# A change to a kernel

A Trainium2 kernel in Tile. Each change is traced through the code before it is run; then its result is given, and at the end why.

## The inputs

From the reference program:

~~~python
D_MODEL = 1024
BATCH = 1
SEQ = 512
DEPTH = 1
DEC_BATCH = 1
DEC_SEQ = 512
PAST_LEN = 128
PLE_DIM = 256
M_HEADS = 4
M_QK = 128
M_V = 256
M_CHUNK = 64
M_CONV = 5
A_HEADS = 8
A_NOPE = 128
A_ROPE = 64
A_V = 128
Q_LORA = 256
KV_LORA = 256
ROPE_THETA = 10000.0
Q_BLOCK = 128
D_FF = -(-(8 * D_MODEL) // (3 * 256)) * 256
EPS = 1e-6
M_QK_W = 2 * M_HEADS * M_QK
M_V_W = M_HEADS * M_V
M_GATE_W = 4 * M_HEADS
MERGE_W = 2 * D_MODEL
IN_SIZES = (M_QK_W, M_V_W, M_V_W, M_GATE_W, Q_LORA, KV_LORA, A_ROPE, MERGE_W)
IN_W = M_QK_W + 2 * M_V_W + M_GATE_W + Q_LORA + KV_LORA + A_ROPE + MERGE_W
kernel_name = "hybrid_mlstm_mla_encoder"
_drawn_inputs = setup_inputs
def setup_inputs(seed: int = 0) -> dict:
    key = jax.random.key(seed)
    ks = jax.random.split(key, 32)
    def nrm(k, shape, scale):
        return jax.random.normal(k, shape, jnp.float32) * scale
    def gain(k, shape):
        return 1.0 + 0.05 * jax.random.normal(k, shape, jnp.float32)
    i_bias = nrm(ks[10], (DEPTH, 2 * M_HEADS), 0.1)
    f_bias = 3.0 + nrm(ks[11], (DEPTH, 2 * M_HEADS), 0.5)
    return {
        "x_prompt": nrm(ks[0], (BATCH, SEQ, D_MODEL), 1.0),
        "x_sample": nrm(ks[1], (DEC_BATCH, DEC_SEQ, D_MODEL), 1.0),
        "p_prompt": nrm(ks[2], (DEPTH, BATCH, SEQ, PLE_DIM), 1.0),
        "p_sample": nrm(ks[3], (DEPTH, DEC_BATCH, DEC_SEQ, PLE_DIM), 1.0),
        "g_mix": gain(ks[4], (DEPTH, D_MODEL)),
        "w_in": nrm(ks[5], (DEPTH, D_MODEL, IN_W), D_MODEL ** -0.5),
        "b_gate": jnp.concatenate([i_bias, f_bias], axis=-1),
        "conv_w": nrm(ks[6], (DEPTH, M_CONV, M_QK_W), M_CONV ** -0.5),
        "g_mhead": gain(ks[7], (DEPTH, M_V_W)),
        "w_mo": nrm(ks[8], (DEPTH, M_V_W, D_MODEL), M_V_W ** -0.5),
        "g_q": gain(ks[9], (DEPTH, Q_LORA)),
        "w_uq": nrm(ks[12], (DEPTH, Q_LORA, A_HEADS * (A_NOPE + A_ROPE)), Q_LORA ** -0.5),
        "g_kv": gain(ks[13], (DEPTH, KV_LORA)),
        "w_ukv": nrm(ks[14], (DEPTH, KV_LORA, A_HEADS * (A_NOPE + A_V)), KV_LORA ** -0.5),
        "w_ao": nrm(ks[15], (DEPTH, A_HEADS * A_V, D_MODEL), (A_HEADS * A_V) ** -0.5),
        "w_out": nrm(ks[16], (DEPTH, D_MODEL, D_MODEL), D_MODEL ** -0.5),
        "g_ffn": gain(ks[17], (DEPTH, D_MODEL)),
        "w_gate": nrm(ks[18], (DEPTH, D_MODEL, D_FF), D_MODEL ** -0.5),
        "w_up": nrm(ks[19], (DEPTH, D_MODEL, D_FF), D_MODEL ** -0.5),
        "w_down": nrm(ks[20], (DEPTH, D_FF, D_MODEL), D_FF ** -0.5),
        "w_ple": nrm(ks[21], (DEPTH, PLE_DIM, D_MODEL), PLE_DIM ** -0.5),
        "w_ple_gate": nrm(ks[22], (DEPTH, D_MODEL, D_MODEL), D_MODEL ** -0.5),
        "g_final": gain(ks[23], (D_MODEL,)),
    }
def setup_inputs(seed=0):
    import zlib
    import numpy as np
    out = dict(_drawn_inputs(seed))
    spreads = {}
    factors = {'g_mhead': 17.293, 'g_q': 8.0, 'g_kv': 8.0, 'g_ffn': 6.006}
    for name, (base, spread) in spreads.items():
        noise = np.random.default_rng([zlib.crc32(name.encode()), seed]).standard_normal(out[name].shape)
        drawn = base * np.exp(spread * noise) if base else spread * noise
        out[name] = __import__('jax').numpy.asarray(drawn.astype(out[name].dtype))
    for name, factor in factors.items():
        out[name] = (out[name] * factor).astype(out[name].dtype)
    return out
~~~

## The kernel

This version passes the check below. Parts that the changes do not touch are left out, as marked.

~~~python
from contextlib import ExitStack
import concourse.bass as bass
import concourse.tile as tile
from concourse import mybir
from concourse._compat import with_exitstack
F32 = mybir.dt.float32
F32R = mybir.dt.float32r
I32 = mybir.dt.int32
AF = mybir.ActivationFunctionType
ALU = mybir.AluOpType
PSUM = bass.MemoryType.PSUM
DRAM = bass.MemoryType.DRAM
P = 128
T = 512
NB = T // P
G = 2
# ... lines 17 to 19 left out
AH = 8
# ... lines 21 to 54 left out
def encoder_kernel(ctx: ExitStack, tc: tile.TileContext, a):
# ... lines 56 to 69 left out
    V, S, E, GP = (Engine(e) for e in (nc.vector, nc.scalar, nc.tensor, nc.gpsimd))
    cp = ctx.enter_context(tc.tile_pool(name="const", bufs=1))
    sm = ctx.enter_context(tc.tile_pool(name="sm", bufs=1))
    dr = ctx.enter_context(tc.tile_pool(name="dr", bufs=1, space=DRAM))
# ... lines 74 to 86 left out
    WP = Slots("WP", wst=2, whi=2, wlo=2)
# ... lines 88 to 114 left out
    GP.tensor_copy(out=onesr, in_=one.to_broadcast([P, P]))
    ones = onesr.bitcast(F32)
    first = cp.tile([P, 1], F32, name="first")
    S.activation(out=first, in_=one, func=AF.Copy, scale=one)
    rcol = [cp.tile([P, 2 * NB], F32, name=f"rcol{g}") for g in range(G)]
    hg = cp.tile([P, 8], F32, name="hg")
    V.tensor_scalar(out=hg, in0=cols[:, 24:32], scalar1=0.5, scalar2=None, op0=ALU.mult)
    def lo_of(out, src, hi, e=V):
        e.tensor_tensor(out=out, in0=src, in1=hi.bitcast(F32), op=ALU.subtract)
    def split(src, sl, tag, n, e=V):
        hi = sl(tag, n + "h", F32R)
        S.copy(hi, src)
        lo = sl(tag, n + "l", F32R)
        lo_of(lo, src, hi, e)
        return hi, lo
    def weight(src):
        n = src.shape[-1]
        st = WP("wst", "wst", F32, (P, 1024))
        nc.sync.dma_start(st[:, :n], src)
        hi = WP("whi", "whi", F32R, (P, 1024))
        S.copy(hi[:, :n], st[:, :n])
        lo = WP("wlo", "wlo", F32R, (P, 1024))
        lo_of(lo[:, :n], st[:, :n], hi[:, :n])
        return hi, lo
    last_mm = [None]
    def proj1(w, x, nk=KD, off=0, bn="mm", tok=slice(0, T), mid=None):
        whi, wlo = w
        bk = bank(bn)[:, tok]
# ... lines 143 to 158 left out
        V.tensor_scalar(out=v, in0=src, scalar1=scale, scalar2=EPS, op0=ALU.mult, op1=ALU.add)
        sh = tl("ri", I32)
        V.tensor_scalar(out=sh, in0=v.bitcast(I32), scalar1=1, scalar2=None, op0=ALU.logical_shift_right)
        y0 = tl("ry", I32) if w == 8 else sh
        V.tensor_scalar(out=y0, in0=sh, scalar1=-1, scalar2=MAGIC, op0=ALU.mult, op1=ALU.add)
        y = y0.bitcast(F32)
        t = tl("rt")
        V.tensor_tensor(out=t, in0=y, in1=y, op=ALU.mult)
        V.tensor_tensor(out=t, in0=t, in1=v, op=ALU.mult)
        t2 = tl("ru")
        V.scalar_tensor_tensor(out=t2, in0=t, scalar=-10.0 / 3, in1=t, op0=ALU.add, op1=ALU.mult)
        y1 = tl("rx") if w == 8 else y
        V.scalar_tensor_tensor(out=y1, in0=t2, scalar=5.0, in1=y, op0=ALU.add, op1=ALU.mult)
        t = tl("rt")
        V.tensor_tensor(out=t, in0=y1, in1=y1, op=ALU.mult)
        V.scalar_tensor_tensor(out=t, in0=t, scalar=-27.0 / 1024, in1=v, op0=ALU.mult, op1=ALU.mult)
        y2 = tl("rw") if w == 8 else t2
        V.scalar_tensor_tensor(out=y2, in0=t, scalar=0.5625, in1=y1, op0=ALU.add, op1=ALU.mult)
# ... lines 177 to 186 left out
        V.tensor_copy(out=rh, in_=r)
        rl = sm.tile([P, 8], F32, name=nm("rl"), tag="rl", bufs=2)[:, 0 : 2 * nb]
        V.tensor_tensor(out=rl, in0=r, in1=rh.bitcast(F32), op=ALU.subtract)
# ... lines 190 to 218 left out
        def add(self, src, keep=False, tok=slice(0, T)):
# ... lines 220 to 228 left out
        hi = sl(tag, n + "h", F32R)
        S.activation(out=hi, in_=src, func=AF.Copy, scale=gcol)
        lo = sl(tag, n + "l", F32R)
        V.scalar_tensor_tensor(out=lo, in0=src, scalar=gcol, in1=hi.bitcast(F32), op0=ALU.mult, op1=ALU.subtract)
        return hi, lo
    LAT = Slots("LAT", "right", raw=8)
    H = Slots("H", h=32, rs=2)
# ... lines 236 to 249 left out
    def raw(bk, sl=LAT):
# ... lines 251 to 256 left out
    wst, wq = (WP("wst", "wst", F32, (P, 1024)) for _ in range(2))
    half = [slice(0, T), slice(T, 2 * T)]
# ... lines 259 to 269 left out
    for _ in range(WARM):
# ... lines 271 to 274 left out
        (hi, lo), c, st_ = parts[i], half[n], (wst, wq)[i]
        S.copy(hi[:, c], st_[:, c])
        lo_of(lo[:, c], st_[:, c], hi[:, c])
    def slices(bks, g, i, *ks):
        for k in ks:
# ... lines 280 to 284 left out
            E.matmul(bk, wlo[:, c], hi, start=False, stop=k == KD - 1)
# ... lines 286 to 322 left out
    def hproj(w, g, out, bk=None):
        V.tensor_tensor(out=out, in0=rs1[g], in1=proj1(w, h[g]) if bk is None else bk, op=ALU.mult)
        return out
    gsd = [dr.tile([64, T], F32, name=f"gsd{g}") for g in range(G)]
    rid = [dr.tile([16, T], F32, name=f"rid{i}") for i in range(2)]
    lfd = dr.tile([16, T], F32, name="lfd")
    for g in range(G):
        s = EV("ch", "gsb")
        V.tensor_tensor(out=s, in0=early["gate", g], in1=rs1[g], op=ALU.mult)
        S.activation(out=s, in_=s, func=AF.Identity, bias=col("b_gate"))
# ... lines 333 to 336 left out
        nc.sync.dma_start(gsd[g], s[0:64])
# ... lines 338 to 345 left out
    GP.memset(aug, 0.0)
    GP.memset(aug[:, 0, :, 0:1], 1.0)
    masks = []
    for d in range(2):
        m = MC.pool.tile([P, P], F32, name=f"mask{d}")
        nc.sync.dma_start(m, a["mask"][d])
        masks.append(m)
    def row(n):
# ... lines 354 to 358 left out
    V.scalar_tensor_tensor(out=u, in0=lf, scalar=-1.0, in1=lf, op0=ALU.mult, op1=ALU.min)
    S.activation(out=u, in_=u, func=AF.Exp)
    V.tensor_scalar(out=z, in0=u, scalar1=2.0, scalar2=None, op0=ALU.add)
    V.reciprocal(out=z, in_=z)
    V.tensor_tensor(out=z, in0=u, in1=z, op=ALU.mult)
    V.tensor_tensor(out=u, in0=z, in1=z, op=ALU.mult)
    V.tensor_scalar(out=q, in0=u, scalar1=1.0 / 17, scalar2=None, op0=ALU.mult)
    for n in (15, 13, 11, 9, 7, 5, 3):
        V.scalar_tensor_tensor(out=q, in0=q, scalar=1.0 / n, in1=u, op0=ALU.add, op1=ALU.mult)
    V.scalar_tensor_tensor(out=q, in0=q, scalar=1.0, in1=z, op0=ALU.add, op1=ALU.mult)
    V.tensor_scalar(out=lf, in0=lf, scalar1=0.0, scalar2=None, op0=ALU.min)
    V.scalar_tensor_tensor(out=lf, in0=q, scalar=-2.0, in1=lf, op0=ALU.mult, op1=ALU.add)
    nc.sync.dma_start(lfd.rearrange("r (c t) -> (r c) t", c=8), lf)
    ri_n = row("rin")
    rf_n = row("rfn")
    for t, r in ((ri_n, rid[0]), (rf_n, lfd)):
        GP.memset(t, 0.0)
# ... lines 376 to 378 left out
        V.tensor_copy(out=dst[0:32], in_=src[0:32])
        V.tensor_copy(out=dst[32:64], in_=src[32:64, ::-1])
    ri = row("ri")
    rf = row("rf")
    flip(rf, rf_n)
    flip(ri, ri_n)
    b = row("b")
    rmask = row("rm")
    GP.memset(rmask, 1.0)
    GP.memset(rmask.rearrange("p (a b) -> p a b", a=NB)[:, :, 0:1], 0.0)
    V.tensor_tensor_scan(out=b, data0=rmask, data1=rf, initial=0.0, op0=ALU.mult, op1=ALU.add)
    A = [row(f"A{d}") for d in range(NB)]
    V.tensor_tensor(out=A[0], in0=ri, in1=b, op=ALU.subtract)
    M = row("M")
    mprev = sm.tile([64, 4], F32, name="mprev")
    GP.memset(mprev, 0.0)
    for i in range(NB):
        c = slice(i * P, (i + 1) * P)
# ... lines 397 to 402 left out
    for d in range(1, NB):
        GP.tensor_copy(out=A[d][:, (NB - d) * P : T], in_=A[0][:, (NB - d) * P : T])
# ... lines 405 to 413 left out
    em = row("em")
    V.tensor_tensor(out=em, in0=b, in1=M, op=ALU.add)
    S.activation(out=em, in_=em, func=AF.Exp, scale=-1.0)
    V.tensor_scalar(out=M, in0=M, scalar1=-1.0, scalar2=None, op0=ALU.mult)
    Mn = row("Mn")
    flip(Mn, M)
    nc.sync.dma_start(nmd, Mn)
    for d in range(NB + 1):
        src = A[d] if d < NB else em
        fl = row("fl")
        flip(fl, src)
        tp = bank("tpc")
        for j in range(NB):
            E.transpose(tp[:, j * 64 : (j + 1) * 64], fl[:, j * P : (j + 1) * P], ident[0:64, 0:64])
# ... lines 428 to 430 left out
    M1 = Slots("M1", qk=8, tr=4, to=4, va=4, S=8)
    R.close()
    M2 = Slots("M2", w=1, ph=2, pl=2, hm=2)
    hzd = [[dr.tile([P, T], F32, name=f"hzd{g}_{c}") for c in range(8)] for g in range(G)]
    mst = [None] * MH
    def mlstm_proj(hd):
        qk = [[None, None] for _ in range(G)]
        for qi, nme in enumerate(["q", "k"]):
            w = w8(f"{nme}{hd}")
            ch = 4 * qi + hd
            for g in range(G):
# ... lines 442 to 453 left out
                qk[g][qi] = split(acc, M1, "qk", nme)
        va = []
        wv = [w8(f"v{2 * hd + c}") for c in range(2)]
        for g in range(G):
            v2 = [M1("va", "va", F32R, (P, NB, 258)) for _ in range(2)]
            for i in range(2):
                GP.tensor_copy(out=v2[i][:, :, 256:258], in_=aug[:, i])
            bks = [bank(), bank()]
            for i in range(NB):
                out = bks[i // 2][:, 256 * (i % 2) : 256 * (i % 2) + 256]
                tb = slice(i * P, (i + 1) * P)
                for k in range(KD):
                    whi, wlo = wv[k // 4]
                    n = slice(256 * (k % 4), 256 * (k % 4) + 256)
                    hi, lo = h[g][k]
                    E.matmul(out, hi[:, tb], whi[:, n], start=k == 0, stop=False)
                    E.matmul(out, lo[:, tb], whi[:, n], start=False, stop=False)
                    E.matmul(out, hi[:, tb], wlo[:, n], start=False, stop=k == KD - 1)
            for i in range(NB):
# ... lines 473 to 476 left out
                V.scalar_tensor_tensor(
                    out=lo_, in0=src, scalar=sc, in1=hi_.bitcast(F32), op0=ALU.mult, op1=ALU.subtract
                )
            va.append(v2)
        sts = []
        for g in range(G):
            (qh, ql), (kh, kl) = qk[g]
            st = []
            for j in range(NB):
                c = slice(j * P, (j + 1) * P)
                bk = bank("sT")
                E.matmul(bk, kh[:, c], qh, start=True, stop=False)
                E.matmul(bk, kh[:, c], ql, start=False, stop=False)
                E.matmul(bk, kl[:, c], qh, start=False, stop=True)
                s = M1("S", "st")
                S.activation(out=s, in_=bk, func=AF.Copy, scale=0.25 * P**-0.5)
                st.append(s)
            sts.append(st)
        to = [[None] * 2 for _ in range(G)]
        for c in range(2):
            w = w8(f"o{2 * hd + c}")
            for g in range(G):
                to[g][c] = hproj(w, g, M1("to", "to"))
                S.activation(out=to[g][c], in_=to[g][c], func=AF.Tanh, scale=0.5)
                hc = hg[:, 2 * hd + c : 2 * hd + c + 1]
                S.activation(out=to[g][c], in_=to[g][c], func=AF.Identity, scale=hc, bias=hc)
        mst[hd] = (sts, va, to)
    def mlstm_chain(hd, g):
        sts, va, to = mst[hd]
        st = sts[g]
# ... lines 507 to 510 left out
        for d in range(2):
# ... lines 512 to 515 left out
            GP.tensor_tensor(
# ... lines 517 to 523 left out
            for j in range(NB):
# ... lines 525 to 534 left out
                cc = slice(offs[j] * P, (offs[j] + len(blocks)) * P)
                V.tensor_tensor(out=w[:, cc], in0=w[:, cc], in1=st[j][:, lo_i * P : hi_i * P], op=ALU.mult)
            S.copy(phi, w)
            lo_of(plo, w, phi)
            for i in range(NB):
# ... lines 540 to 542 left out
                for j in js:
                    n = offs[j] + (i - j if d == 0 else i)
                    pc = slice(n * P, (n + 1) * P)
# ... lines 546 to 548 left out
                for n, (l, r) in enumerate(terms):
                    E.matmul(bk, l, r, start=n == 0, stop=n == len(terms) - 1)
# ... lines 551 to 565 left out
        rs = rsqrt(ssq, NB, 1.0 / 256)
        for i in range(NB):
            V.tensor_scalar(out=hm[:, i, :], in0=hm[:, i, :], scalar1=rs[:, i : i + 1], scalar2=None, op0=ALU.mult)
        for c in range(2):
            tp = bank("ht")
            for i in range(NB):
                E.transpose(tp[:, i * P : (i + 1) * P], hm[:, i, c * P : (c + 1) * P], ident)
            zt = EV("ch", "hz")
            V.tensor_tensor(out=zt, in0=to[g][c], in1=tp, op=ALU.mult)
            nc.sync.dma_start(hzd[g][2 * hd + c], zt)
    def lat_norms():
        pairs = [(n, gn, g) for n, gn in (("ckv", "g_kv"), ("cq", "g_q")) for g in range(G)]
        pc = bank("ssc")
        for j, (n, gn, g) in enumerate(pairs):
            sq = [M1("tr", "sq") for _ in range(2)]
            for i in range(2):
                S.activation(out=sq[i], in_=early[f"{n}{i}", g], func=AF.Square)
            GP.tensor_tensor(out=sq[0], in0=sq[0], in1=sq[1], op=ALU.add)
            sumsq(pc[:, 8 * j : 8 * j + 8], sq[:1])
        ro = sm.tile([P, 32], F32, name="ro")
        for j, (n, gn, g) in enumerate(pairs):
            c = slice(8 * j, 8 * j + 8)
# ... lines 588 to 590 left out
        for j, (n, gn, g) in enumerate(pairs):
            c = slice(8 * j, 8 * j + 8)
            V.scalar_tensor_tensor(
                out=r[:, c], in0=r[:, c], scalar=SCALE if n == "cq" else 1.0, in1=rcol[g], op0=ALU.mult, op1=ALU.mult
            )
            bc = spread(r[:, c], lambda: M1("tr", "diag", F32R))
            for i in range(2):
                t = early[f"{n}{i}", g]
                V.scalar_tensor_tensor(out=t, in0=t, scalar=col(gn, i), in1=bc, op0=ALU.mult, op1=ALU.mult)
    mlstm_proj(0)
    for hd in range(MH):
        for g in range(G):
            if (hd, g) == LATN:
                lat_norms()
            mlstm_chain(hd, g)
        if hd < MH - 1:
            mlstm_proj(hd + 1)
    tmd = [[dr.tile([P, T], F32, name=f"tmd{g}_{c}") for c in range(KD)] for g in range(G)]
    tad = [[dr.tile([P, T], F32, name=f"tad{g}_{c}") for c in range(KD)] for g in range(G)]
    def merge_gate(name, dst, c):
        w = w8(f"{name}{c}")
        for g in range(G):
            t = hproj(w, g, EV("bk", "tg"))
            S.activation(out=t, in_=t, func=AF.Tanh, scale=0.5)
            nc.sync.dma_start(dst[g][c], t)
    bulk = [(n, d, c) for c in range(KD) for n, d in (("gm", tmd), ("ga", tad))]
    for _ in range(BULK[0]):
        merge_gate(*bulk.pop(0))
    M2.close()
    M1.close()
    MC.close()
    banks("P2", dict(pj=2, sc=3, tp=2, av=1), pj="mm pj", sc="sc", tp="pt", av="av")
# ... lines 623 to 644 stand in the diff
    ozd = [[dr.tile([P, T], F32, name=f"ozd{g}_{c}") for c in range(AH)] for g in range(G)]
    rsd = [[dr.tile([NB, P], F32, name=f"rsd{g}_{c}") for c in range(AH)] for g in range(G)]
    cos = Q.pool.tile([P, T], F32, name="cos")
    nc.sync.dma_start(cos, a["cos"])
    sin = Q.pool.tile([P, T], F32, name="sin")
    nc.sync.dma_start(sin, a["sin"])
    def rope_steps(t, s, nblk):
        n = 32 * nblk
        for i in range(nblk):
            f, o = slice(32 * i, 32 * i + 32), slice(32 * (i ^ 1), 32 * (i ^ 1) + 32)
# ... lines 655 to 686 stand in the diff
        rsteps[m, g] = rope_steps(t, AX("rt", "rs"), 4)
    def rot(m, g, n):
        for _ in range(n):
            next(rsteps[m, g])
    def rot_hi(m, g):
        t = rots[m, g]
        qst[m, g] = st = [Q("qst", "qs", F32R) for _ in range(2)]
        for i in range(2):
            f = slice(64 * i, 64 * i + 64)
            S.copy(st[i][f], t[f])
    def rot_lo(m, g):
        t, st = rots[m, g], qst[m, g]
        for i in range(2):
            f, o = slice(64 * i, 64 * i + 64), slice(64 - 64 * i, 128 - 64 * i)
            V.tensor_tensor(out=st[i][o], in0=t[f], in1=st[i][f].bitcast(F32), op=ALU.subtract)
    def proj_hi(to, u, n, off):
        hd, g = halves_[u]
        bk = proj1(was[hd], lat[n][g], 2, off, "pj")
        hi = Q("qkv", "qh", F32R)
        S.copy(hi, bk)
        to[u] = (hi, Q("qkv", "ql", F32R), bk)
    def proj_lo(to, u):
        hi, lo, bk = to[u]
        lo_of(lo, bk, hi)
    def v_load(u):
        hd, g = halves_[u]
        vt = vts[u] = Q("vt", "avt")
        c = hd % 4 * P
        nc.sync.dma_start(vt.rearrange("p (a b) -> p a b", a=NB), vd[g][hd // 4].rearrange("a p c -> p a c")[:, :, c : c + P])
    def score(u, i):
        hd, g = halves_[u]
# ... lines 718 to 724 left out
        x, c, q2 = att[u], slice(i * P, (i + 1) * P), qst[hd // 2, g][hd % 2]
        bk = x["bk"][i] = bank("sc")
        E.matmul(bk, qn[u][0][:, c], kn[u][0], start=True, stop=False)
        E.matmul(bk, qn[u][0][:, c], kn[u][1], start=False, stop=False)
        E.matmul(bk, q2[:, c], kst[g][0], start=False, stop=False)
        E.matmul(bk, q2[:, c], kst[g][1], start=False, stop=False)
        E.matmul(bk, qn[u][1][:, c], kn[u][0], start=False, stop=True)
        V.tensor_reduce(out=x["mx"][:, i : i + 1], in_=bk, axis=mybir.AxisListType.X, op=ALU.max, negate=True)
    def expo(u, i):
        x = att[u]
        p = x["p"][i] = Q("p", "p")
# ... lines 736 to 738 left out
    def turn(u, i):
        x = att[u]
        if i == 0:
            x["ph"] = Q("ph", "aph", F32R, (P, NB, T))
            x["pl"] = Q("pl", "apl", F32R, (P, NB, T))
        tp = bank("pt")
        for j in range(NB):
            E.transpose(tp[:, j * P : (j + 1) * P], x["p"][i][:, j * P : (j + 1) * P], ident)
        x["tp"][i] = tp.rearrange("p (a b) -> p a b", a=NB)
        S.copy(x["ph"][:, :, i * P : (i + 1) * P], x["tp"][i])
    def turn_lo(u, i):
        x, c = att[u], slice(i * P, (i + 1) * P)
        lo_of(x["pl"][:, :, c], x["tp"][i], x["ph"][:, :, c])
    def sums_row(u):
        hd, g = halves_[u]
        x = att[u]
        tp = bank("pt")
        E.transpose(tp[0:NB, 0:P], x["rc"], ident)
        rb = x["rb"] = Q("rb", "rb")
        S.copy(rb[0:NB, 0:P], tp[0:NB, 0:P])
        GP.dma_start(rsd[g][hd], rb[0:NB, 0:P])
        GP.dma_start(rb, rsd[g][hd].rearrange("a p -> (a p)")[None, :].to_broadcast([P, T]))
    def weigh(u):
        x, (vh, vl) = att[u], vn[u]
        ob = x["ob"] = bank("av")
        for j in range(NB):
            c = slice(j * P, (j + 1) * P)
            E.matmul(ob, vh[:, c], x["ph"][:, j], start=j == 0, stop=False)
            E.matmul(ob, vl[:, c], x["ph"][:, j], start=False, stop=False)
        for j in range(NB):
            E.matmul(ob, vh[:, j * P : (j + 1) * P], x["pl"][:, j], start=False, stop=j == NB - 1)
    def weighed(u):
        hd, g = halves_[u]
        x = att[u]
        o = EV("ch", "oz")
        S.copy(o, x["ob"])
        GP.tensor_tensor(out=o, in0=o, in1=x["rb"], op=ALU.mult)
        nc.sync.dma_start(ozd[g][hd], o)
    def load(src, sl=EV, tag="bk", n="ld"):
# ... lines 778 to 781 left out
    NAMES = ("P1", "P2", "P7", "P6", "P5", "Q4", "P3")
    def op(name, n, dt):
        return (H if name in ("P1", "P2", "P7", "P6") else late["OP"])("h", n, dt)
    class Ops:
        def __init__(self, raw, tmp, sums):
            self.raw, self.tmp, self.sums = raw, tmp, sums
# ... lines 788 to 792 left out
        def part(self, name, k):
            if name in ("P1", "P2", "P3"):
                return self.get({"P1": "a", "P2": "c", "P3": "d"}[name], k)
            add = self.sums(name).tensor_tensor
            if name == "P7":
                t = self.t[k] = self.tmp() or self.get("b", k)
                add(out=t, in0=self.get("b", k), in1=self.get("d", k), op=ALU.subtract)
            elif name == "P6":
                t = self.t[k]
                add(out=t, in0=t, in1=self.get("a", k), op=ALU.subtract)
            elif name == "P5":
                t = self.get("a", k)
                add(out=t, in0=t, in1=self.get("b", k), op=ALU.subtract)
            elif k in self.t:
                t = self.t[k]
                add(out=t, in0=t, in1=self.get("c", k), op=ALU.add)
            else:
                t = self.get("c", k)
                add(out=t, in0=t, in1=self.get("a", k), op=ALU.subtract)
                add(out=t, in0=t, in1=self.get("d", k), op=ALU.subtract)
            return t
        def need(self, name, ks=range(4)):
            x = self.x.setdefault(name, [])
            for k in ks:
                if len(x) == k:
                    src = self.part(name, k)
                    hi = op(name, "xh", F32R)
                    S.copy(hi, src)
                    lo = op(name, "xl", F32R)
                    lo_of(lo, src, hi)
                    x.append((hi, lo))
    wpn, wsn = [0], [0]
    def wpair():
        sl, tag = ((WP, "whi"), (WP, "wlo"), (WX, "wp"), (WP, "whi"), (WP, "wlo"))[wpn[0] % 5]
        wpn[0] += 1
        return sl(tag, "wp", F32R, (P, 1024))
    def wsplit(src):
        n, t = src.shape[-1], wpair()
        hi, lo = t[:, 0:n], t[:, n : 2 * n]
        S.copy(hi, src)
        lo_of(lo, src, hi)
        return hi, lo
    class Seven:
        def __init__(self, srcs, kh, ops, out, adds=None):
            n = kh * P
            self.adds = adds or GP
            st = []
            for sl, src in zip((WP, WX) if wsn[0] % 4 < 2 else (WX, WP), srcs):
                t = sl("wst", "wst", F32, (P, 1024))
                S.dma_start(t[:, : 2 * n], src)
                st += [t[:, 0:n], t[:, n : 2 * n]]
            wsn[0] += 1
            self.st, self.n, self.kh, self.ops, self.out = st, n, kh, ops, out
            self.bk, self.w = {}, {}
        def weights(self, name):
            n, (a11, a12, a21, a22) = self.n, self.st
            if name == "P1":
                src = a11
            elif name == "P2":
                src = a12
            elif name == "P7":
# ... lines 854 to 856 left out
            elif name == "P6":
# ... lines 858 to 867 left out
        def product(self, name):
            if name == "P6" and "P7" not in self.w:
                self.w["P7"] = self.weights("P7")
            if name not in self.w:
                self.w[name] = self.weights(name)
            whi, wlo = self.w[name]
            b, first = {"P1": ("b1", 1), "P6": ("b1", 0), "P5": ("b1", 0), "P3": ("b1", 0), "P2": ("b0", 1),
                        "P7": ("b2", 1), "Q4": ("b2", 0)}[name]
# ... lines 876 to 879 left out
            for k in range(self.kh):
                c = slice(k * P, (k + 1) * P)
                hi, lo = self.ops.x[name][k]
                E.matmul(bk, whi[:, c], hi, start=bool(first) and k == 0, stop=False, **sk)
                E.matmul(bk, whi[:, c], lo, start=False, stop=False, **sk)
                E.matmul(bk, wlo[:, c], hi, start=False, stop=k == self.kh - 1, **sk)
            self.out(name, self.bk)
    def chain(quads, head=False, look=4):
        order = [(0, n) for n in ("P1", "P2", "P7")]
        if head:
            order = [(0, "P1"), (0, "P2"), (1, "P1"), (1, "P2"), (0, "P7"), (0, "P6"), (0, "P5"), (0, "Q4"), (1, "P7"), (0, "P3")]
        full = ("P6", "+P1", "P5", "+P2", "Q4", "+P7", "P3")
        ends = {
            len(quads) - 3: ("P6", "+P1", "P5", "+P2", "Q4", "P3"),
            len(quads) - 2: ("P6", "P7", "P5", "+P1", "Q4", "P3"),
            len(quads) - 1: ("P6", "P7", "P5", "P2", "Q4", "P3"),
        }
        for i in range(1 if head else 0, len(quads)):
            for n in ends.get(i, full):
                if n[0] != "+":
                    order.append((i, n))
                elif i + 1 < len(quads):
                    order.append((i + 1, n[1:]))
# ... lines 903 to 906 left out
        for at, (q, n) in enumerate(order):
            for i, m in order[at : at + look + 1]:
                quads[i][0].need(m)
            for i, _ in order[at : at + 2]:
                make(i)
            made[q].product(n)
    def outputs(put):
        keep = {}
        def out(name, bk):
            if name in ("P1", "P6", "P5"):
                t = late["OP"]("ev", "u")
                S.copy(t, bk["b1"])
                keep[name] = t
            if name in ("P2", "P5", "Q4"):
                t = keep[{"P2": "P1", "P5": "P5", "Q4": "P6"}[name]]
                b = bk["b0" if name == "P2" else "b2"]
                V.tensor_tensor(out=t, in0=b, in1=t, op=ALU.add if name == "P2" else ALU.subtract)
                put({"P2": (0, 0), "P5": (1, 1), "Q4": (1, 0)}[name], t)
            if name == "P3":
                put((0, 1), bk["b1"])
        return out
    evn = [0]
    def ev4(n):
        evn[0] += 1
        return EV(("ch", "bk")[evn[0] % 2], n)
    def load4(src):
        t = ev4("ld")
        nc.sync.dma_start(t, src)
        return t
    stage = [(H, "rs"), (H, "rs"), (EV, "bk"), (EV, "bk")]
    raws = [0]
    def hraw(g, k):
        raws[0] += 1
        return load(hzd[g][k], *stage[raws[0] % 4])
    hops = Ops(hraw, None, lambda n: V if n == "P7" else GP)
    hops.tmp = lambda: None
    z1d = [[dr.tile([P, T], F32, name=f"z1d{g}_{c}") for c in range(KD)] for g in range(G)]
    def put_z(c):
        def put(at, t):
            cc, g = c + 4 * at[0], at[1]
            m = load4(tmd[g][cc])
            V.scalar_tensor_tensor(out=m, in0=m, scalar=1.0, in1=t, op0=ALU.add, op1=ALU.mult)
            nc.sync.dma_start(z1d[g][cc], m)
        return put
    def pair(kind, c, ops, put):
# ... lines 952 to 994 stand in the diff
            expo(u, 1)
# ... lines 996 to 1001 stand in the diff
        if now:
            vn[u] = [Q("qkv", n, F32R) for n in ("vh", "vl")]
            S.copy(vn[u][0], vts[u])
# ... lines 1005 to 1030 stand in the diff
        if now:
            turn(u, 0)
            turn_lo(u, 0)
            score(u, 2)
# ... lines 1035 to 1048 stand in the diff
            proj_lo(qn, u + 1)
        if now:
# ... lines 1051 to 1066 stand in the diff
    assert not bulk
    Q.close()
    late["OP"] = Slots("OP", h=24, sg=4, ev=8)
    yr = [[None] * KD for _ in range(G)]
    banks("PF", dict(b0=2, b1=3, b2=2, sp=1), b0="b0", b1="b1", b2="b2", sp="sp")
    def put_y(c):
        def put(at, t):
            cc, g = c + 4 * at[0], at[1]
            z = load4(z1d[g][cc])
            y = load(tad[g][cc], late["OP"] if c == 0 else X2, "sg" if c == 0 else "x")
            V.scalar_tensor_tensor(out=y, in0=y, scalar=1.0, in1=t, op0=ALU.add, op1=ALU.mult)
            V.tensor_tensor(out=y, in0=y, in1=z, op=ALU.add)
            yr[g][cc] = y
        return put
    oops = Ops(lambda g, k: load(ozd[g][k], X2, "x"), lambda: late["OP"]("ev", "t"), lambda n: V)
    chain(
        [pair("mo", c, hops, put_z(c)) for c in range(4)] + [pair("ao", c, oops, put_y(c)) for c in range(4)],
    )
    y = [[None] * KD for _ in range(G)]
    for g in range(G):
        for k in (0, 4, 1, 5, 2, 6, 3, 7):
            t = yr[g][k]
            hi = H("h", "yh", F32R)
            S.activation(out=hi, in_=t, func=AF.Copy, scale=0.5)
            lo = H("h", "yl", F32R)
            V.scalar_tensor_tensor(out=lo, in0=t, scalar=0.5, in1=hi.bitcast(F32), op0=ALU.mult, op1=ALU.subtract)
            y[g][k] = (hi, lo)
    OP = late["OP"]
    banks("P3", dict(mm=5, tp=1, bc=2), mm="mm", tp="ssc", bc="rbc")
# ... lines 1096 to 1099 left out
    x2 = [[None] * KD for _ in range(G)]
    ss = [SumSq(sl, "tr") for _ in range(G)]
    pc, r2, rs2 = {}, {}, {}
    def sums(g, b0=0, nb=NB):
# ... lines 1104 to 1109 left out
        V.scalar_tensor_tensor(out=t, in0=x2[g][k], scalar=col("g_ffn", k), in1=rs2[g], op0=ALU.mult, op1=ALU.mult)
# ... lines 1111 to 1115 left out
        bk = proj1(w, y[g], mid=mid)
        x = load(a[f"x{g}"][c], X2, "x", "x2")
        V.tensor_tensor(out=x, in0=x, in1=bk, op=ALU.add)
# ... lines 1119 to 1124 left out
    for c in range(KD):
        nxt = w8(f"out{c + 1}") if c < KD - 1 else None
        pinned[0] = c == KD - 1
        out_proj(1, c, w, {0: lambda: sums(0), 1: lambda: spread2(0)}.get(c))
# ... lines 1129 to 1131 left out
        if 2 <= c < 6:
            h2.need("P1", [c - 2])
            h2.need("P2", [c - 2])
        if c == 3:
            pp = [[split(load(a[f"p{g}"][k], OP, "ev"), OP, "h", "pl") for k in range(2)] for g in range(G)]
        if c == 5:
            st = [load(a["wple"][i // 2][:, i % 2 * T : i % 2 * T + T], OP, "ev") for i in range(4)]
            wpn[0] = 2
            wple.append(wsplit(st[0]))
    emd = [[dr.tile([P, T], F32, name=f"emd{g}_{c}") for c in range(KD)] for g in range(G)]
# ... lines 1142 to 1147 left out
    def emb(n):
        for _ in range(n):
            c, g = todo.pop(0)
            while len(wple) < min(4, c // 2 + 2):
                i = len(wple)
                wple.append(wsplit(st[i]))
            t = em_tile()
            S.copy(t, proj1(wple[c // 2], pp[g], 2, (c % 2) * 256))
            nc.sync.dma_start(emd[g][c], t)
    emb(2)
    sums(1)
# ... lines 1159 to 1169 left out
    for n in ("P7", "P6", "P3", "P5", "Q4"):
# ... lines 1171 to 1174 left out
    def sg_tile():
        sl_, tag = ((H, "rs"), (OP, "sg"), (EV, "ch"), (OP, "sg"), (EV, "bk"))[sgn[0] % 5]
        sgn[0] += 1
        return sl_(tag, "sg")
    def gate_up(f1, f2):
        sg, ac = {}, {}
        g_ = V if f2 == NF - 1 else GP
        def gate(at, t):
            sg[at] = sg_tile()
            S.activation(out=sg[at], in_=t, func=AF.Silu)
        def up(at, t):
            e = V if at == (0, 1) else g_
            e.tensor_tensor(out=sg[at], in0=sg[at], in1=t, op=ALU.mult)
            ac[at] = sg[at]
            if len(ac) == 4:
                a_, b_, c_, d_ = (ac[x] for x in ((0, 0), (0, 1), (1, 0), (1, 1)))
                t1, t3, t2, t4 = (OP("ev", "t") for _ in range(4))
                g_.tensor_tensor(out=t1, in0=a_, in1=b_, op=ALU.subtract)
                g_.tensor_tensor(out=t3, in0=b_, in1=d_, op=ALU.subtract)
                g_.tensor_tensor(out=t2, in0=t3, in1=a_, op=ALU.subtract)
                g_.tensor_tensor(out=t4, in0=t2, in1=c_, op=ALU.add)
                for n, t_ in zip(NAMES, (a_, c_, t3, t2, t1, t4, d_)):
                    actd[f1, n] = dr.tile([P, T], F32, name=nm("actd"))
                    (GP if f2 == NF - 1 else nc.sync).dma_start(actd[f1, n], t_)
        def make(kind, put):
            e = V if f1 == 0 or f2 == NF - 1 else GP
            return h2, lambda: Seven([a["w8"][W8[f"{kind}{f}"]] for f in (f1, f2)], 4, h2, outputs(put), e)
        return [make("fg", gate), make("fu", up)]
    class Loaded:
        def __init__(self, f0, nk):
            self.f0, self.nk, self.x = f0, nk, {}
        def need(self, name):
            if name not in self.x:
                self.x[name] = []
                for j in range(self.nk):
                    src = load(actd[self.f0 + j, name], OP, "ev")
                    hi = op(name, "xh", F32R)
                    S.copy(hi, src)
                    lo = op(name, "xl", F32R)
                    lo_of(lo, src, hi)
                    self.x[name].append((hi, lo))
    def add_to(c1, c2):
        def put(to, b, op=ALU.add):
            V.tensor_tensor(out=to, in0=to, in1=b, op=op)
        def out(name, bk):
            if name == "P1":
                put(x2[0][c1], bk["b1"])
            elif name == "P2":
                put(x2[0][c1], bk["b0"])
            elif name == "P6":
                put(x2[0][c2], bk["b1"], ALU.subtract)
            elif name == "P5":
                put(x2[1][c2], bk["b1"], ALU.subtract)
# ... lines 1228 to 1233 left out
    def down(pi, f0, nk):
        ld = Loaded(f0, nk)
        return [
            (
                ld,
                lambda c=c: Seven(
                    [a[f"wd{pi}"][c], a[f"wd{pi}"][c + 1]], nk, ld, add_to(c, c + 1), V if c in (0, KD - 2) else GP
# ... lines 1241 to 1255 left out
    x3 = [[None] * KD for _ in range(G)]
    for c in range(KD):
        for g in range(G):
            x3[g][c] = split(x2[g][c], H, "h", "x")
    ss = [SumSq(sl, "h") for _ in range(G)]
    def halves(c):
        st = (WP, WX)[c % 2]("wst", "wst", F32, (P, 1024))
        nc.sync.dma_start(st, a["w8"][W8[f"pg{c}"]])
        return [wsplit(st[:, j * T : (j + 1) * T]) for j in range(2)]
    def proj2(ws, x, tok=slice(0, T), mid=None):
        bk = bank()[:, tok]
        for k in range(KD):
            if mid and k == 6:
                mid()
            whi, wlo = ws[k // 4]
            c = slice(k % 4 * P, k % 4 * P + P)
            hi, lo = (v[:, tok] for v in x[k])
            E.matmul(bk, whi[:, c], hi, start=k == 0, stop=False)
            E.matmul(bk, whi[:, c], lo, start=False, stop=False)
            E.matmul(bk, wlo[:, c], hi, start=False, stop=k == KD - 1)
        return bk
    def embed(c, g, bk, tok=slice(0, T), bp=None, keep=False):
        bp = load(emd[g][c], OP, "h") if bp is None else bp
        t, x = sl("h", "pt")[:, tok], x2[g][c][:, tok]
        S.activation(out=t, in_=bk, func=AF.Tanh, scale=0.5)
        V.scalar_tensor_tensor(out=t, in0=t, scalar=1.0, in1=bp[:, tok], op0=ALU.add, op1=ALU.mult)
        V.scalar_tensor_tensor(out=x, in0=t, scalar=0.5, in1=x, op0=ALU.mult, op1=ALU.add)
        ss[g].add(x2[g][c], keep, tok)
    def finish(g, cs, b0=0, nb=NB):
        tok, n = slice(b0 * P, (b0 + nb) * P), nb * P
# ... lines 1286 to 1298 left out
    def scaled(g, cs, b0, nb):
        n = nb * P
        xg = WP("wst", "xg", F32, (P, 1024))[:, 0 : len(cs) * n]
# ... lines 1302 to 1307 left out
    def last_out(g, cs, xg, b0, nb):
        n, k = nb * P, len(cs)
        tok = slice(b0 * P, b0 * P + n)
        x3_ = xg.rearrange("p (c t) -> p c t", c=k)
        V.tensor_tensor(out=x3_, in0=x3_, in1=rs2[g][:, None, :].to_broadcast([P, k, n]), op=ALU.mult)
# ... lines 1313 to 1324 left out
    for s, c in enumerate(cs):
        nxt = halves(c + 1)
        bk = proj2(w, x3[1], mid=(lambda: sums(0)) if s == 0 else (lambda: spread3(0)) if s == 1 else None)
# ... lines 1328 to 1337 left out
    toks = [slice(0, T // 2), slice(T // 2, T)]
    H0 = NB // 2
    bk = [proj2(ws[0], x3[1], toks[0])]
    embed(*last)
    finish(0, [4, 5])
    bk.append(proj2(ws[1], x3[1], toks[0]))
    embed(KD - 2, 1, bk[0], toks[0], bps[0])
    finish(0, [6])
    bk.append(proj2(ws[0], x3[1], toks[1]))
    embed(KD - 1, 1, bk[1], toks[0], bps[1])
    finish(0, [7])
    sums(1, 0, H0)
    inv(1, H0)
    bk.append(proj2(ws[1], x3[1], toks[1]))
# ... lines 1352 to 1357 left out
    sums(1, H0, H0)
# ... lines 1359 to 1368 left out
    H.close()
    EV.close()
    WP.close()
# ... lines 1372 to 1379 left out
def _layout(inputs):
# ... lines 1381 to 1395 left out
    for hd in range(MH):
# ... lines 1397 to 1401 left out
    for hd in range(MH):
# ... lines 1403 to 1409 left out
    wv = np.concatenate([i["w_ukv"][0][:, 256 * hd + 128 : 256 * hd + 256] for hd in range(AH)], axis=1)
    wv = wv.reshape(2, P, 2, T).transpose(2, 1, 0, 3).reshape(2, P, 2 * T)
    wa = np.zeros((AH, P, 768), f)
    for hd in range(AH):
# ... lines 1414 to 1457 left out
~~~

## The check

Each version is built for the chip and then run in the instruction-level simulator with its race detector on. The run must end, and the outputs must be finite and agree with the reference within bounds. A version can fail by a data race, a semaphore race, a deadlock, NaN or inf, wrong values, a read of memory that it has not written, or a refusal by the build. The simulator fills memory that was never written with NaN and refuses most reads of bytes that still belong to an earlier tile. Tile gives a tile its slot at its first write; tiles of one tag take their slots in the order in which the code first writes them, while other ready work may be reordered; a deadlock over slots is found when the kernel is built.

## Change 1, to the kernel above

~~~diff
--- before.py
+++ after.py
@@ -623,22 +623,24 @@
     Q = Slots("Q", vt=2, rb=1, qkv=12, qst=4, p=3, ph=1, pl=1)
     QL = Slots("QL", lat=16)
     lat = {}
-    for n in ("ckv", "cq"):
+    for n in ("cq", "ckv"):
         lat[n] = [[split(early[f"{n}{i}", g], QL, "lat", n) for i in range(2)] for g in range(G)]
     LAT.close()
     AX = Slots("AX", "right", rt=4)
     vd = [[dr.tile([NB, P, T], F32, name=f"vd{g}{i}") for i in range(2)] for g in range(G)]
-    for half in range(2):
-        whi, wlo = weight(a["wv"][half])
+    def v_proj(half):
+        st = WP("wst", "wst", F32, (P, 1024))
+        nc.sync.dma_start(st, a["wv"][half])
+        w = [split(st[:, k * T : (k + 1) * T], H, "h", "wv") for k in range(2)]
         for g in range(G):
             for i in range(NB):
                 bk = bank()
                 for k in range(2):
-                    n = slice(T * k, T * k + T)
+                    whi, wlo = w[k]
                     hi, lo = (x[:, i * P : (i + 1) * P] for x in lat["ckv"][g][k])
-                    E.matmul(bk, hi, whi[:, n], start=k == 0, stop=False)
-                    E.matmul(bk, lo, whi[:, n], start=False, stop=False)
-                    E.matmul(bk, hi, wlo[:, n], start=False, stop=k == 1)
+                    E.matmul(bk, hi, whi, start=k == 0, stop=False)
+                    E.matmul(bk, lo, whi, start=False, stop=False)
+                    E.matmul(bk, hi, wlo, start=False, stop=k == 1)
                 t = EV(("ch", "bk")[i % 2], "av")
                 S.copy(t, bk)
                 nc.sync.dma_start(vd[g][half][i], t)
@@ -655,32 +657,23 @@
             yield V.tensor_tensor(out=s[o], in0=t[f], in1=sin[f], op=ALU.mult)
         yield V.tensor_tensor(out=t[0:n], in0=t[0:n], in1=cos[0:n], op=ALU.mult)
         yield V.tensor_tensor(out=t[0:n], in0=t[0:n], in1=s[0:n], op=ALU.add)
-    kst = []
-    for g in range(G):
-        gs = AX("rt", "gs")
-        nc.sync.dma_start(gs[0:64], gsd[g])
-        for _ in rope_steps(gs, AX("rt", "rs"), 2):
-            pass
-        kh = Q.pool.tile([P, T], F32R, name=f"kh{g}")
-        kl = Q.pool.tile([P, T], F32R, name=f"kl{g}")
-        for o in (0, 64):
-            S.copy(kh[o : o + 64], gs[0:64])
-        for o in (0, 64):
-            V.tensor_tensor(out=kl[o : o + 64], in0=gs[0:64], in1=kh[0:64].bitcast(F32), op=ALU.subtract)
-        kst.append((kh, kl))
     halves_ = [(hd, g) for hd in range(AH) for g in range(G)]
     NU = len(halves_)
     was, wload, qn, kn, vn, vts, rots, rsteps, qst, att = ({} for _ in range(10))
     def wa_load(hd):
         wload[hd] = WP("wst", "wst", F32, (P, 1024))
         nc.sync.dma_start(wload[hd][:, 0:768], a["wa"][hd])
-    def wa_split(hd):
-        w = was[hd] = [WP(n, n, F32R, (P, 1024)) for n in ("whi", "wlo")]
-        st = wload[hd]
-        for c in (slice(256, 768), slice(0, 256)):
-            if c.start == 256 or hd in (0, 1, 3, 5):
-                S.copy(w[0][:, c], st[:, c])
-                lo_of(w[1][:, c], st[:, c], w[0][:, c])
+    QK, RO = slice(256, 768), slice(0, 256)
+    def wa_hi(hd, c):
+        if hd not in was:
+            was[hd] = [WP(n, n, F32R, (P, 1024)) for n in ("whi", "wlo")]
+        S.copy(was[hd][0][:, c], wload[hd][:, c])
+    def wa_lo(hd, c):
+        hi, lo = was[hd]
+        lo_of(lo[:, c], wload[hd][:, c], hi[:, c])
+    def wa_split(hd, c):
+        wa_hi(hd, c)
+        wa_lo(hd, c)
     def rot_proj(m, g):
         t = rots[m, g] = AX("rt", "rp")
         S.copy(t, proj1(was[max(2 * m - 1, 0)], lat["cq"][g], 2, 0, "pj"))
@@ -952,43 +945,83 @@
         e = V if (kind, c) in (("mo", 3), ("ao", 0)) else GP
         srcs = [a["w8"][W8[f"{kind}{i}"]] for i in (c, c + 4)]
         return ops, lambda: Seven(srcs, 4, ops, outputs(put), e)
-    for hd in range(2):
-        wa_load(hd)
-        wa_split(hd)
-    v_load(0)
+    wa_load(0)
+    wa_split(0, RO)
+    wa_split(0, QK)
     for g in range(G):
         rot_proj(0, g)
+    for to, n, off in ((kn, "ckv", 512), (qn, "cq", 256)):
+        proj_hi(to, 0, n, off)
+        proj_lo(to, 0)
+    for g in range(G):
         rot(0, g, 6)
         rot_hi(0, g)
         rot_lo(0, g)
-    for to, n, off in ((kn, "ckv", 512), (qn, "cq", 256)):
-        proj_hi(to, 0, n, off)
-        proj_lo(to, 0)
-    rot_proj(1, 0)
+    kst = []
+    for g in range(G):
+        gs = AX("rt", "gs")
+        nc.sync.dma_start(gs[0:64], gsd[g])
+        for _ in rope_steps(gs, AX("rt", "rs"), 2):
+            pass
+        kh = Q.pool.tile([P, T], F32R, name=f"kh{g}")
+        kl = Q.pool.tile([P, T], F32R, name=f"kl{g}")
+        for o in (0, 64):
+            S.copy(kh[o : o + 64], gs[0:64])
+        for o in (0, 64):
+            V.tensor_tensor(out=kl[o : o + 64], in0=gs[0:64], in1=kh[0:64].bitcast(F32), op=ALU.subtract)
+        kst.append((kh, kl))
+    v_proj(0)
+    wa_load(1)
+    v_proj(1)
+    v_load(0)
+    hlo = {}
     def hop_load(k):
         for x in "acbd":
             hops.get(x, k)
-    def hop_hi(n, k):
-        src = hops.part(n, k)
+    def hop_hi(n, k, src=None):
+        src = hops.part(n, k) if src is None else src
         hi, lo = op(n, "xh", F32R), op(n, "xl", F32R)
         S.copy(hi, src)
         hops.x.setdefault(n, []).append((hi, lo))
-        return lo, src, hi
+        hlo[n] = (lo, src, hi)
     hop_load(0)
     pinned[0] = True
     for u in range(NU + 1):
         now, then, nxt = u < NU, u > 0, u + 1 < NU
         m, r = u // 4, u % 4
+        more = m < 3
+        def at(row, *alts):
+            return row == r and all(alts)
+        sub = None
+        if at(3, now):
+            hops.sums = lambda n: V if n == "P7" or m == 3 else GP
+            sub = hops.part("P6", m)
         if now:
             score(u, 0)
+        if at(1):
+            hop_hi("P1", m)
+            hop_hi("P2", m)
+        if at(3, more):
+            rot_hi(m + 1, 0)
+        if now:
             expo(u, 0)
             score(u, 1)
         if nxt:
             v_load(u + 1)
-            if r == 0 and m < 3:
+            if at(0, more):
                 wa_load(2 * m + 2)
-            if r == 2 and m < 3:
+            if at(2, more):
                 wa_load(2 * m + 3)
+        if at(0, 0 < m < 4):
+            rot(m, 1, 1)
+            lo_of(*hlo["P6"])
+            hop_load(m)
+        if at(1, more):
+            rot(m + 1, 0, 1)
+        if at(2):
+            lo_of(*hlo["P2"])
+        if at(3, more):
+            rot_lo(m + 1, 0)
         if then:
             turn(u - 1, 3)
         if now:
@@ -996,6 +1029,12 @@
         if then:
             V.reciprocal(out=att[u - 1]["rc"], in_=att[u - 1]["den"])
             turn_lo(u - 1, 3)
+        if at(0, 0 < m < 4):
+            rot(m, 1, 1)
+        if at(1, more):
+            rot(m + 1, 0, 1)
+        if at(2):
+            p7 = hops.part("P7", m)
         if nxt:
             proj_hi(kn, u + 1, "ckv", 512)
             proj_lo(kn, u + 1)
@@ -1005,26 +1044,20 @@
             lo_of(vn[u][1], vts[u], vn[u][0], GP)
         if then:
             sums_row(u - 1)
-        los = []
-        if now and r:
-            for n in (("P1", "P2"), ("P7",), ("P6",))[r - 1]:
-                los.append(hop_hi(n, m))
-            if r == 3 and m < 3:
-                hop_load(m + 1)
-        if r == 0 and 0 < m < 4:
+        if at(0, 0 < m < 4):
             rot_hi(m, 1)
-            rot_lo(m, 1)
-        if m < 3:
-            if r == 0:
-                rot(m + 1, 0, 2)
-            if r == 1:
-                rot(m + 1, 0, 4)
-            if r == 2:
-                rot(m + 1, 1, 4)
-            if r == 3:
-                rot(m + 1, 1, 2)
-                rot_hi(m + 1, 0)
-                rot_lo(m + 1, 0)
+        if at(0, more):
+            wa_split(2 * m + 1, RO)
+        if at(1, more):
+            rot(m + 1, 0, 2)
+        if at(2):
+            hop_hi("P7", m, p7)
+        if at(2, more):
+            rot(m + 1, 0, 2)
+        if at(3, more):
+            rot(m + 1, 1, 2)
+        if at(3, now):
+            hop_hi("P6", m, sub)
         if then:
             weigh(u - 1)
             weighed(u - 1)
@@ -1035,14 +1068,18 @@
             turn(u, 1)
             expo(u, 2)
             turn_lo(u, 1)
-        if r == 1 and m < 3:
-            wa_split(2 * m + 2)
-        if r == 3 and m < 3:
-            wa_split(2 * m + 3)
-        for x in los:
-            lo_of(*x)
+        if at(0, 0 < m < 4):
+            rot_lo(m, 1)
+        if at(3, more):
+            rot(m + 1, 1, 1)
         if nxt:
             proj_hi(qn, u + 1, "cq", 256)
+        if at(0, m == 0):
+            wa_hi(1, QK)
+        if at(1, more):
+            wa_hi(2 * m + 2, QK)
+        if at(3, more):
+            wa_hi(2 * m + 3, QK)
         if now:
             score(u, 3)
         if nxt:
@@ -1051,16 +1088,29 @@
             turn(u, 2)
             expo(u, 3)
             turn_lo(u, 2)
-        if r == 0 and m < 3:
+        if at(0, m == 0):
+            wa_lo(1, QK)
+        if at(1, more):
+            wa_lo(2 * m + 2, QK)
+        if at(3, more):
+            wa_lo(2 * m + 3, QK)
+        if at(1):
+            lo_of(*hlo["P1"])
+        if at(2):
+            lo_of(*hlo["P7"])
+            if more:
+                rot(m + 1, 1, 1)
+        if at(0, more):
+            rot_proj(m + 1, 0)
+        if at(1, more):
             rot_proj(m + 1, 1)
-        if r == 3 and m < 2:
-            rot_proj(m + 2, 0)
         if u == 12:
             AX.close()
             WX = Slots("WX", "right", wst=2, s3=2, wp=1)
         if u == NU - 2:
             QL.close()
             X2 = Slots("X2", "right", x=16)
+    lo_of(*hlo["P6"])
     pinned[0] = False
     hops.r, hops.t = {}, {}
     hops.raw = lambda g, k: load(hzd[g][k], X2, "x")
~~~

### Trace

1. The hunks, in order.
 - `lat` is split for `cq` before `ckv`; the tag `lat` still takes 16 tiles.
 - The `for half` block becomes `v_proj(half)`. It stages in `WP` tag `wst` and splits two [128,512] halves into `H` tag `h`, no longer `whi`/`wlo`.
 - The `kst` block leaves its place. `wa_split` becomes `wa_hi`, `wa_lo` and `wa_split(hd, c)` over `QK` (256:768) and `RO` (0:256).
 - The prologue is reordered: head 0, rope, `kst`, `v_proj(0)`, `wa_load(1)`, `v_proj(1)`, `v_load(0)`.
 - `hop_hi` takes an optional `src` and stores its triple in `hlo`.
 - The unit loop spreads `rot`, `hop_*` and `wa_*` over rows r by `at(...)`. A last `lo_of(*hlo["P6"])` follows the loop.

2. `lat` and `v_proj`. There are 2 names × 2 g × 2 i × 2 = 16 `lat` tiles in 16 slots, and both names exist before any reader. In `v_proj`, `st[:, k*T:(k+1)*T]` covers columns 0:512 and 512:1024, the same columns as the old `n`. The group starts at k=0 with `start=k == 0` and ends at k=1 with `stop=k == 1`: six matmuls into one full bank, as before. Operand types stay F32R for both sides.

3. Do the `wv` tiles fit in `H`? Tag `h` has 32 slots, and the 32 tiles of `h[g][k]` filled them. Their last readers are `hproj` and `mlstm_proj`. The printed code pops `bulk` only in `for _ in range(BULK[0])`, and `assert not bulk` follows the loop, so the printed text gives `h` no reader after `M2.close()`. `v_proj` then needs 4 tiles per half, 8 in all. The hop operands later need 4 names × 4 k × 2 = 32, first written from u=1 on, after the `wv` tiles' last matmuls. Capacity is exactly 32 and the 8 are free by then. Closed.

4. `wst`, two slots. The order is load 0, v_proj(0), load 1, v_proj(1), load 2 (u=0), load 3 (u=2), load 4 (u=4). Load 1 is still live at u=0, since `wa_split(1, RO)` and `wa_lo(1, QK)` come later in that trip; load 2 can take v_proj(1)'s slot. Suppose load 2 had to wait for load 1's slot instead: is there a cycle? The next DMA on sync after it is `v_load(2)` in u=1, and nothing before `wa_lo(1, QK)` needs that. Load 3 is read at u=3 (QK) and u=4 (RO), while load 4 takes load 2's slot, whose last read is `wa_lo(2, QK)` at u=1. Load 5 at u=6 follows load 3's release. No cycle.

5. `was`, two slots in each of `whi` and `wlo`. Is every column written before it is read?
 - `rot_proj(m)` reads columns from `off` 0 of `was[max(2*m-1,0)]`, so RO is needed for heads 0, 1, 3, 5. RO is written in the prologue for 0, and by `wa_split(2*m+1, RO)` at u=0, 4, 8 for 1, 3, 5. `rot_proj(m+1, 0)` stands at the end of those same trips, and `(m+1, 1)` one trip later.
 - QK of head 1 is written at u=0 and first read by `proj_hi(kn, 2)` at u=1. Head 2 is written at u=1 and read at u=3; head 3 at u=3 and read at u=5.
 - `was[2]` replaces `was[0]` at u=1. Head 0's last projection is for unit 1, in trip 0. `was[3]` replaces `was[1]` at u=3; head 1's last readers are trips 1 and 2. Heads 6 and 7, at u=9 and u=11, follow the same pattern.
 All reads follow their writes.

6. Rope steps. `rope_steps` with nblk=4 yields 4+2 = 6 times.
 - For g=0, r=1 gives 1+1+2 and r=2 gives 2, so 6 are done before `rot_hi(m+1, 0)` at r=3.
 - For g=1, r=2 gives 1, r=3 gives 2+1, and the next r=0 gives 1+1, again 6, before `rot_hi(m, 1)`.
 `next` is never called a seventh time. The m=3 trips have `more` false, yet `at(0, 0 < m < 4)` still finishes g=1 at u=12, ahead of `AX.close()` at the end of that trip.

7. `qst`, four slots. `rot_hi(m+1, 0)` now stands early in r=3. Are two slots free? `qst[m, 0]` is read by `score` in r=0 and r=2 only, so it is free. `qst[m, 1]` is read through r=3 and is replaced at the next r=0. Its lo halves are written in that r=0 by `rot_lo(m, 1)`, before r=1's `score`. `rot_lo(m+1, 0)` in r=3 precedes r=0's `score`.

8. `AX` `rt`, four slots. The prologue writes rp00, rp01, rs00, rs01. `gs` then reuses slots released by `rot_lo(0, 0)` and the rope steps, all earlier in code. In the loop, rp10, rs10, rp11 and rs11 make four; rp20 at the end of u=4 follows `rot_lo(1, 0)` at u=3. `kst` is filled before `score` first runs, and each `kh`/`kl` half is written for offsets 0 and 64. Its subtraction reads `gs[0:64]` and `kh[0:64]`, both starting at partition 0, so the Trainium skill's VectorE page raises no hazard of inputs in different quadrants there.

9. Hop data for block m. `hop_load(0)` is in the prologue; `hop_load(m)` at r=0 for m=1..3 follows `lo_of(*hlo["P6"])` of the previous block. P1 and P2 are made at r=1, lo P1 at the end of r=1, lo P2 at r=2. `part("P7")` writes b−d in place at r=2, with its hi and lo copies in r=2. At r=3 `part("P6")` subtracts a in place, after P7's lo has read the tile. Is the P6 lo lost for block 3? u=16 has m=4, so `0 < m < 4` is false; the statement after the loop writes it before `hops.r, hops.t = {}, {}`. Each name is stored once per block before it is overwritten. Closed.

10. Could the slots of `hop_load(m)` deadlock? Tile a uses `H rs`, c and b use `EV bk`, d uses `H rs`. a's last read is P6 at r=3, d's is P7 at r=2, c's is lo P2 at r=2, b's is lo P6 just before. All of these are earlier in code. `weighed` uses `EV` tag `ch`, so it does not compete for `bk`. The new `hops.sums` lambda reads `m` when called; after the loop m is 4, giving GP for everything but P7 as before. Its GP operands are SBUF tiles, which suits the Trainium skill's PSUM page, where GpSimd has no PSUM access.

11. PSUM and closes. `proj_hi`/`proj_lo` pairs, `score`/`expo` and `turn`/`turn_lo` keep their relative order. `rot_proj` at the end of a trip takes a pj bank after `proj_lo(qn, u + 1)` has read its own. `QL.close()` at u=14 comes after `proj_hi(qn, 15)`; the last `rot_proj` is at u=9.

12. `v_load(0)` reads `vd[g][0]`, written by `v_proj(0)` earlier; heads 4–7 read half 1. The new locals are bound before use in the printed text.

13. No fault was found. The riskiest new access is the late `lo` of P6, read by the later chain; the line after the loop, `lo_of(*hlo["P6"])`, closes it. Next is `H` at exactly 32 tiles, closed by the `wv` tiles dying in the prologue. `BULK`, the `EV` slot counts and `load` are left out, and no failure follows from the printed lines. The forecast is a pass.

Verdict before the run: it passes the check (chance of passing: 88 in 100).

### Result

The version passed the check. It also gave the right result on a Trainium2 chip.

## Why change 1 passed

A near version produced NaN or inf:

~~~text
NonfiniteError: vd00_5857 has 65536 nan elements, 100%
~~~

From that version to this one:

~~~diff
--- before.py
+++ after.py
@@ -949,5 +949,4 @@
     wa_split(0, RO)
     wa_split(0, QK)
-    v_load(0)
     for g in range(G):
         rot_proj(0, g)
@@ -975,4 +974,5 @@
     wa_load(1)
     v_proj(1)
+    v_load(0)
     hlo = {}
     def hop_load(k):
@@ -1009,8 +1009,6 @@
         if nxt:
             v_load(u + 1)
-            if at(0, m > 0, more):
+            if at(0, more):
                 wa_load(2 * m + 2)
-            if at(0, m == 0):
-                wa_load(2)
             if at(2, more):
                 wa_load(2 * m + 3)
@@ -1018,4 +1016,5 @@
             rot(m, 1, 1)
             lo_of(*hlo["P6"])
+            hop_load(m)
         if at(1, more):
             rot(m + 1, 0, 1)
@@ -1106,6 +1105,4 @@
         if at(1, more):
             rot_proj(m + 1, 1)
-        if at(3, more):
-            hop_load(m + 1)
         if u == 12:
             AX.close()
~~~

The easiest break was the position of `v_load(0)` relative to `v_proj(0)`. `v_load(u)` copies a [4, 128, 128] slice of `vd[g][hd // 4]` into `vt`; for unit 0 that is `vd[0][0]`, the tile named `vd00`. Its only printed writer is `nc.sync.dma_start(vd[g][half][i], t)`, now inside `v_proj(half)`.

The near version called `v_load(0)` straight after `wa_split(0, QK)`, before `v_proj(0)` had been written in code. The order Tile records follows the code, so this read had no earlier writer and the later store could only be ordered after it. The slice holds 4 × 128 × 128 = 65536 elements, exactly the count in `vd00_5857 has 65536 nan elements, 100%`: DRAM still holding the simulator's NaN fill.

The passing version calls `v_proj(0)`, `wa_load(1)`, `v_proj(1)`, then `v_load(0)`, so the load follows the stores. In the earlier kernel the inline `for half in range(2):` stood above the same call and protected it; turning it into a function made the order depend on the call sites.

The deciding rule, a read must follow its writer in code, comes from the code and the message. What the near version does on a chip: not run.

The trace in hindsight. The forecast was right. Step 12 decided it: "`v_load(0)` reads `vd[g][0]`, written by `v_proj(0)` earlier" is the order the near version lacked, although step 13 ranked the late P6 `lo` as riskier. Recounted: 16 `lat` tiles, 8 `wv` tiles, 32 hop operands, 6 rope steps per group, last `rot_proj` at u=9. Step 3 rested partly on unseen users of `h`, and step 10 on unseen `EV` slot counts; the pass settles that the build found no slot deadlock in this version.

To carry over. When an inline block that fills a DRAM tile becomes a function and its loader moves too, check that each call that fills the part read stands in code before the first load of it.
